# A change to a kernel

A Trainium2 kernel in raw Bass for eight cores. Each change is traced through the code before it is run; then its result is given, and at the end why.

## The inputs

From the reference program:

~~~python
D_MODEL = 1024
BATCH = 8
SEQ = 2048
DEPTH = 2
HEAD_DIM = 64
CONV_CH = D_MODEL // 4
LRU_WIDTH = D_MODEL // 4
LRU_HEADS = LRU_WIDTH // HEAD_DIM
ATT_WIDTH = D_MODEL // 2
ATT_HEADS = ATT_WIDTH // HEAD_DIM
D_MIX = CONV_CH + LRU_WIDTH + ATT_WIDTH
D_IN_PROJ = 2 * CONV_CH + 2 * LRU_WIDTH + 3 * ATT_WIDTH
IN_SPLITS = (CONV_CH, 2 * CONV_CH, 2 * CONV_CH + LRU_WIDTH, 2 * CONV_CH + 2 * LRU_WIDTH,
             2 * CONV_CH + 2 * LRU_WIDTH + ATT_WIDTH, 2 * CONV_CH + 2 * LRU_WIDTH + 2 * ATT_WIDTH)
CONV_KERNEL = 31
LRU_CONV_KERNEL = 4
LRU_C = 8.0
DILATED_PATTERNS = ((128, 1), (512, 4), (2048, 16))
ROPE_THETA = 10000.0
N_MEM = 256
MEM_HEADS = 4
MEM_HEAD_DIM = D_MODEL // MEM_HEADS
D_FF = 2816
FFN_CONV_KERNEL = 3
EPS = 1e-6
def setup_inputs(seed: int = 0) -> dict:
    key = jax.random.key(seed)
    ks = iter(jax.random.split(key, 40))
    L = DEPTH
    f32 = jnp.float32
    def nrm(shape, fan_in):
        return jax.random.normal(next(ks), shape, f32) * (fan_in ** -0.5)
    def gain(shape):
        return 1.0 + 0.05 * jax.random.normal(next(ks), shape, f32)
    def bias(shape):
        return 0.02 * jax.random.normal(next(ks), shape, f32)
    x = jax.random.normal(next(ks), (BATCH, SEQ, D_MODEL), f32)
    mem = jax.random.normal(next(ks), (BATCH, N_MEM, D_MODEL), f32)
    u = jax.random.uniform(next(ks), (L, LRU_WIDTH), f32, 0.9, 0.999)
    a0 = u ** (1.0 / LRU_C)
    lru_lambda = jnp.log(a0) - jnp.log1p(-a0)
    blk = LRU_WIDTH // LRU_HEADS
    return {
        "x": x,
        "mem": mem,
        "g_mix_pre": gain((L, D_MODEL)),
        "w_in": nrm((L, D_MODEL, D_IN_PROJ), D_MODEL),
        "conv_w": nrm((L, CONV_KERNEL, CONV_CH), CONV_KERNEL),
        "conv_b": bias((L, CONV_CH)),
        "conv_ln_g": gain((L, CONV_CH)),
        "conv_ln_b": bias((L, CONV_CH)),
        "lru_conv_w": nrm((L, LRU_CONV_KERNEL, LRU_WIDTH), LRU_CONV_KERNEL),
        "lru_conv_b": bias((L, LRU_WIDTH)),
        "lru_w_a": nrm((L, LRU_HEADS, blk, blk), blk),
        "lru_b_a": bias((L, LRU_WIDTH)),
        "lru_w_i": nrm((L, LRU_HEADS, blk, blk), blk),
        "lru_b_i": bias((L, LRU_WIDTH)),
        "lru_lambda": lru_lambda,
        "w_out": nrm((L, D_MIX, D_MODEL), D_MIX),
        "g_mix_post": gain((L, D_MODEL)),
        "g_mem_pre": gain((L, D_MODEL)),
        "g_mem_kv": gain((L, D_MODEL)),
        "w_mem_q": nrm((L, D_MODEL, D_MODEL), D_MODEL),
        "w_mem_kv": nrm((L, D_MODEL, 2 * D_MODEL), D_MODEL),
        "w_mem_o": nrm((L, D_MODEL, D_MODEL), D_MODEL),
        "g_mem_post": gain((L, D_MODEL)),
        "g_ffn_pre": gain((L, D_MODEL)),
        "w_up": nrm((L, D_MODEL, 2 * D_FF), D_MODEL),
        "ffn_conv_w": nrm((L, FFN_CONV_KERNEL, 2 * D_FF), FFN_CONV_KERNEL),
        "ffn_conv_b": bias((L, 2 * D_FF)),
        "w_down": nrm((L, D_FF, D_MODEL), D_FF),
        "g_ffn_post": gain((L, D_MODEL)),
    }
~~~

## The kernel

This version passes the check below. Parts that the changes do not touch are left out, as marked.

~~~python
import contextlib
import numpy as np
import concourse.bass as bass
import concourse.mybir as mybir
from concourse.bass_utils import run_bass_kernel_spmd
F32 = mybir.dt.float32
BF16 = mybir.dt.bfloat16
AF = mybir.ActivationFunctionType
ALU = mybir.AluOpType
S = 2048
D = 1024
NL = 2
TB = 512
NTB = 4
NMEM = 256
DFF = 2816
NGC = 22
HT = 1024
# ... lines 19 to 23 left out
for _n, _w in [("g_mix_pre", 8), ("g_mix_post", 8), ("g_mem_pre", 8), ("g_mem_kv", 8), ("g_mem_post", 8),
               ("g_ffn_pre", 8), ("g_ffn_post", 8), ("conv_w", 64), ("conv_b", 2), ("conv_ln_g", 2),
               ("conv_ln_b", 2), ("lru_conv_w", 8), ("lru_conv_b", 2), ("lru_b_a", 2), ("lru_b_i", 2),
               ("lru_lambda", 2), ("ffn_conv_w", 132), ("ffn_conv_b", 44)]:
    PC[_n] = _o
    _o += _w
NPAR = -(-_o // 8) * 8
W_IN_EXT = 2560
SEMAPHORES = ["setup_sp", "setup_pool", "masks", "xin0", "xin1", "xin2", "xin3", "xin4", "sqv", "xst0", "xst1", "xre0", "xre1", "consts", "full", "sq", "rs", "h", "x",
# ... lines 33 to 39 stand in the diff
    return slice(h * HT, (h + 1) * HT)
class Book:
    def __init__(self, handles, past):
        self.handles, self.past = handles, past
        self.count = {s: 0 for s in handles}
        self.spot = {}
        self.seen = {}
        self.bank_of, self.in_bank, self.next_bank, self.held = {}, {}, 0, {}
        self.rings, self.slot_of = {}, {}
    def hit(self, sem, *events, by=1):
        self.count[sem] += by
        for e in events:
            self.spot[e] = (sem, self.count[sem])
        return self.handles[sem], by
    def due(self, engine, *events):
        args = []
        for e in events:
            if self.past is None:
                continue
            sem, value = self.past.spot[e]
            if self.seen.get((engine, sem), 0) < value:
                self.seen[(engine, sem)] = value
                args.append((self.handles[sem], value))
        return args
    def open_tile(self, tile, banks=1, hold=False, at=None):
        b = self.next_bank if at is None else at
        while at is None and b % banks or any(b + i in self.held for i in range(banks)):
            b = (b + 1) % 8
        self.next_bank = (b + banks) % 8
        emptied = []
        for i in range(b, b + banks):
            if i in self.in_bank and ("emptied", self.in_bank[i]) not in emptied:
                emptied.append(("emptied", self.in_bank[i]))
            self.in_bank[i] = tile
            if hold:
                self.held[i] = tile
        self.bank_of[tile] = b
        return b, emptied
    def close_tile(self, tile):
        self.held = {b: t for b, t in self.held.items() if t != tile}
    def bank(self, tile):
        return self.bank_of[tile] if self.past is None else self.past.bank_of[tile]
    def take(self, ring, n, key):
        held = self.rings.setdefault(ring, [])
        i = len(held)
        held.append(key)
        self.slot_of[(ring, key)] = i % n
        return i % n, [held[i - n]] if i >= n else []
    def slot(self, ring, key):
        return (self if self.past is None else self.past).slot_of.get((ring, key), 0)
class Weave:
    def __init__(self):
        self.sides = []
    def add(self, side, delay=0, every=1):
        one = [side, delay, every]
        self.sides.append(one)
        return one
# ... lines 97 to 99 left out
    def tick(self):
        for one in list(self.sides):
            if one[1] > 0:
                one[1] -= 1
            else:
                one[1] = one[2] - 1
                self.step(one)
    def finish(self, *some):
        for one in (some or list(self.sides)):
            while one in self.sides:
                self.step(one)
class Weights:
# ... lines 112 to 120 left out
        self.index = {w: n for n, w in enumerate(self.order)}
        self.asked = 0
    def slot(self, w):
        return self.index[w] % 4
def program(nc, bk, wts, dr, sb, psum):
    ps = [psum[:, b * TB:(b + 1) * TB] for b in range(8)]
    XH, HH, PAR, MSK, MEAN, IDENT, CST = (sb[n] for n in ("XH", "HH", "PAR", "MSK", "MEAN", "IDENT", "CST"))
    SQY, SQX, RS, WS = (sb[n] for n in ("SQY", "SQX", "RS", "WS"))
    WV, VS, GW, CSN, RT, QT, KT, VR, PP, P2, OS, R2, CA = (
        sb[n] for n in ("WV", "VS", "GW", "CSN", "RT", "QT", "KT", "VR", "PP", "P2", "OS", "R2", "CA"))
    UPB, STG, X4, TAPS, EYE, SGT, AC, BG, BX = (sb[n] for n in ("UPB", "STG", "X4", "TAPS", "EYE", "SGT", "AC", "BG", "BX"))
# ... lines 132 to 138 stand in the diff
        c = PC[name] + i
        return PAR[:, l, c:c + 1]
    def pair(b):
        return psum[:, b * TB:b * TB + HT]
    def yf(h, c):
        return YFH[h][:, c, :] if c < 4 else YFX[h][:, c - 4, :]
    def mixed(kc):
        return CA[:, kc, :] if kc < 2 else (BG[:, kc - 2, :] if kc < 4 else QT[:, kc - 4, :])
# ... lines 147 to 154 left out
    def pe_stat_y(pe, nm):
        tile = ("norm", nm)
        b, emptied = bk.open_tile(tile, 2, hold=True)
        for c in range(8):
            for w in bk.due("pe", ("consts",), ("sq", nm, c), *(emptied if c == 0 else [])):
                pe.wait_ge(*w)
            for tq in range(2):
                mm = pe.matmul(ps[b + tq], MEAN, SQY[:, bk.slot("sqy", (nm, c)), tbs(tq)], start=c == 0, stop=c == 7)
            mm.then_inc(*bk.hit("full", ("sq_used", nm, c), *([("full", tile)] if c == 7 else [])))
            yield
        bk.close_tile(tile)
    def pe_stat_x(pe, nm):
        tile = ("norm", nm)
        b, emptied = bk.open_tile(tile, 2, hold=True)
        for c in range(8):
            for tq in range(2):
                for w in bk.due("pe", ("consts",), ("sq", nm, c, tq), *(emptied if c == 0 else [])):
                    pe.wait_ge(*w)
                pe.matmul(ps[b + tq], MEAN, SQX[:, bk.slot("sqx", (nm, c, tq)), :], start=c == 0, stop=c == 7).then_inc(
                    *bk.hit("full", ("sq_used", nm, c, tq), *([("full", tile)] if c == 7 and tq == 1 else [])))
            yield
        bk.close_tile(tile)
    def act_root(act, nm, width=HT):
        tile = ("norm", nm)
        b = bk.bank(tile)
        slot, prev = bk.take("rs", 2, nm)
        for w in bk.due("act", ("consts",), ("full", tile), *[("rs_used", key) for key in prev]):
            act.wait_ge(*w)
        act.activation(out=RS[:, slot, 0:width], in_=psum[:, b * TB:b * TB + width], func=AF.Ln, bias=EPSAP, scale=1.0).then_inc(
            *bk.hit("rs", ("rs_ln", nm), ("emptied", tile)))
        for w in bk.due("act", ("rs_ln", nm)):
            act.wait_ge(*w)
        act.activation(out=RS[:, slot, 0:width], in_=RS[:, slot, 0:width], func=AF.Exp, scale=-0.5).then_inc(
            *bk.hit("rs", ("rs", nm)))
# ... lines 189 to 191 left out
    def act_pre(act, nm):
        l, kind, h = nm
        for c in range(8):
            for tq in range(2):
                slot, prev = bk.take("sqx", 4, (nm, c, tq))
# ... lines 197 to 200 left out
                act.activation(out=SQX[:, slot, :], in_=XH[h][:, c, tbs(tq)], func=AF.Square).then_inc(
# ... lines 202 to 206 left out
    def dve_first(dve):
        for c in range(8):
# ... lines 209 to 211 left out
            dve.tensor_tensor(out=SQX[:, bk.slot("sqx", (FIRST, c, 1)), :], in0=x, in1=x, op=ALU.mult).then_inc(
# ... lines 213 to 221 left out
    def dve_pre(dve, nm):
        l, kind, h = nm
        for c in range(8):
            for w in bk.due("dve", ("rs", nm), x_made(nm, c), *h_free(nm)):
                dve.wait_ge(*w)
            dve.scalar_tensor_tensor(out=HH[h][:, c, :], in0=XH[h][:, c, :], scalar=par(l, "g_" + kind, c),
                                     in1=RS[:, bk.slot("rs", nm), :], op0=ALU.mult, op1=ALU.mult).then_inc(
                *bk.hit("h", ("h", l, kind, c, h), *([("rs_used", nm)] if c == 7 else [])))
            yield
    def dve_post(dve, nm, src):
        l, kind, h = nm
        def scale(c):
            for w in bk.due("dve", ("rs", nm), ("y", l, kind, h, c)):
                dve.wait_ge(*w)
            dve.scalar_tensor_tensor(out=src(h, c), in0=src(h, c), scalar=par(l, "g_" + kind, c), in1=RS[:, bk.slot("rs", nm), :],
                                     op0=ALU.mult, op1=ALU.mult).then_inc(
                *bk.hit("ynorm", ("ynorm", nm, c), *([("rs_used", nm)] if c == 7 else [])))
        scale(0)
        for c in range(8):
            if c < 7:
                scale(c + 1)
            for w in bk.due("dve", ("ynorm", nm, c), *([("x_back", l, h)] if kind == "mix_post" else [])):
                dve.wait_ge(*w)
            dve.tensor_tensor(out=XH[h][:, c, :], in0=XH[h][:, c, :], in1=src(h, c), op=ALU.add).then_inc(
                *bk.hit("x", ("x", nm, c), ("y_used", l, kind, h, c)))
            yield
    def run(side):
        for _ in side:
            pass
# ... lines 251 to 253 left out
    def by(side, n):
# ... lines 255 to 257 left out
    def pe_proj(pe, tile, w, rhs, events, used=False):
        b, emptied = bk.open_tile(tile)
        s = wts.slot(w)
        for kc in range(8):
            for x in bk.due("pe", *((("w", w), *emptied) if kc == 0 else ()), *events(kc)):
                pe.wait_ge(*x)
            mm = pe.matmul(ps[b], WS[:, s, kc, :], rhs(kc), start=kc == 0, stop=kc == 7)
        mm.then_inc(*bk.hit("full", ("full", tile), *([("w_used", w)] if used else [])))
    def pe_half(pe, tile, w, rhs, events):
        b, emptied = bk.open_tile(tile, 2)
        s = wts.slot(w)
        for tq in range(2):
            for kc in range(8):
                for x in bk.due("pe", *((("w", w), *emptied) if kc + tq == 0 else ()), *events(kc)):
                    pe.wait_ge(*x)
                mm = pe.matmul(ps[b + tq], WS[:, s, kc, :], rhs(kc, tq), start=kc == 0, stop=kc == 7)
        mm.then_inc(*bk.hit("full", ("full", tile), ("w_used", w)))
# ... lines 275 to 281 left out
    def pool_feed(pool, last):
        while wts.asked <= min(last, len(wts.order) - 1):
# ... lines 284 to 287 left out
            pool.dma_start(out=WS[:, n % 4, :, :], in_=w_source(w)).then_inc(*bk.hit("ws%d" % (n % 4), ("w", w), by=16))
# ... lines 289 to 294 left out
        for oc in range(8):
            pe_half(pe, ("y", l, kind, h, oc), (wname, l, h, oc), lambda kc, tq: src(kc)[:, tbs(2 * h + tq)], lambda kc: mixed_made(l, h, kc))
            weave.tick()
    def act_y(act, l, kind, h, oc, dst, before):
        tile = ("y", l, kind, h, oc)
        nm = (l, kind, h)
        slot, prev = bk.take("sqy", 2, (nm, oc))
        for w in bk.due("act", ("full", tile), *[("sq_used", *key) for key in prev]):
            act.wait_ge(*w)
        act.activation(out=SQY[:, slot, :], in_=pair(bk.bank(tile)), func=AF.Square).then_inc(*bk.hit("sq", ("sq", nm, oc)))
        for w in bk.due("act", *before):
            act.wait_ge(*w)
        act.copy(out=dst(h, oc), in_=pair(bk.bank(tile))).then_inc(*bk.hit("y", tile, ("emptied", tile)))
    def act_proj_out(act, weave, l, kind, h, free):
        for oc in range(8):
# ... lines 310 to 317 left out
        for i, (g, tq) in enumerate(GROUPS):
# ... lines 319 to 342 left out
    def pe_v(pe, l, blk):
        tile = ("v", l, blk)
        h, i = blk // 8, blk % 8
        b, emptied = bk.open_tile(tile)
        for kc in range(8):
            for w in bk.due("pe", *((("wv", l), *emptied) if kc == 0 else ()), ("h", l, "mix_pre", kc, h)):
                pe.wait_ge(*w)
            mm = pe.matmul(ps[b], HH[h][:, kc, 128 * i:128 * i + 128], WV[:, kc, :], start=kc == 0, stop=kc == 7)
        mm.then_inc(*bk.hit("full", ("full", tile)))
    def act_project(act, weave, l, h):
# ... lines 353 to 381 left out
        for ch in range(2):
            for tq in range(2):
                tb = 2 * h + tq
                tile = ("a_gate", l, ch, tb)
                before = [("glu", l, *glu_at(4 * h + 2 * ch + tq - 2))] if 4 * h + 2 * ch + tq >= 2 else []
# ... lines 387 to 393 left out
        for tq in range(2):
# ... lines 395 to 400 left out
        for tq in range(2):
# ... lines 402 to 419 left out
        for i, (g, tq) in enumerate(GROUPS):
# ... lines 421 to 482 left out
        n, slot = rotation(h, g, tq, qk)
# ... lines 484 to 520 left out
        for tq in range(2):
# ... lines 522 to 539 left out
        for i, (g, tq) in enumerate(GROUPS):
# ... lines 541 to 555 left out
        sp.dma_start(out=dr["xd"][h, c], in_=XH[h][:, c, :]).then_inc(*bk.hit("xst%d" % h, ("x_stored", l, h), by=16))
# ... lines 557 to 559 left out
    LAST = {20 * p + 7 + 4 * m: (p, m) for p in range(4) for m in range(4)}
# ... lines 561 to 596 left out
        b, emptied = bk.open_tile(tile, 2, at=2 * (t % 2))
# ... lines 598 to 607 left out
        mm.then_inc(*bk.hit("full", ("full", tile)))
# ... lines 609 to 646 left out
        mm.then_inc(*bk.hit("full", ("pv_done", l, u), *([("full", tile), ("full", sums)] if t in LAST else []),
                            *([("v_used", l, p, pat)] if m == 3 and i == 1 else [])))
# ... lines 649 to 677 left out
            mm.then_inc(*bk.hit("full", ("full", tile)))
    def pe_ln(pe, l, tb, kind):
        tile = (kind, l, tb)
        b, emptied = bk.open_tile(tile, at=7)
# ... lines 682 to 685 left out
        mm.then_inc(*bk.hit("full", ("full", tile)))
# ... lines 687 to 697 left out
            mm.then_inc(*bk.hit("full", ("full", tile), *([("lru_full", l, it)] if a else [])))
    def pe_gate(pe, l, it, n):
        ch, hf = it_at(it)
        a, tq = n // 2, n % 2
        tile = ("lru", l, it, n)
        b, emptied = bk.open_tile(tile, at=6)
# ... lines 704 to 706 left out
            *bk.hit("full", ("full", tile), *([("lru_full", l, it)] if n == 3 else [])))
# ... lines 708 to 769 left out
        tile = ("norm", l, tb)
# ... lines 771 to 773 left out
            *bk.hit("rs", ("ln_ln", l, tb), ("emptied", tile)))
# ... lines 775 to 815 left out
        a, tq = n // 2, n % 2
# ... lines 817 to 847 left out
        before = [("lru_full", l, it - 1)] if it % 2 else [("full", ("norm", (l - 1, "ffn_post", 1)))] if it == 0 and l else []
# ... lines 849 to 907 left out
        for at, name in ((8, "lru_b_a"), (10, "lru_b_i"), (12, "conv_ln_g"), (14, "conv_ln_b")):
# ... lines 909 to 944 left out
    def dve_tap(dve, l, it, j):
# ... lines 946 to 948 left out
        if j == 0:
# ... lines 950 to 953 left out
            else:
                before = [("y_used", l - 1, "ffn_post", 1, 7)] if l else []
# ... lines 956 to 997 left out
        for h, c, before in ([(0, c, [("u", l, 3, 3), *[("x4", l, n) for n in (5, 6, 7)]]) for c in range(6)] + [(0, 6, [("cat", l, 1, 2)])] + [(1, c, [("lru_out", l, 3)]) for c in range(4)]
                             + [(0, 7, [("full", ("conv", l, 1, 3))])] + [(1, c, [("full", ("conv", l, 1, 3))]) for c in range(4, 8)]):
# ... lines 1000 to 1003 left out
    def sp_taps(sp, l, n):
        tb, ch = n // 2, n % 2
        before = [("full", ("conv", l, ch_, tb_)) for tb_, ch_ in [((n - 3) // 2, (n - 3) % 2)] if n >= 3]
        for w in bk.due("sp", ("upad", l), *[("glu", l, ch, i) for i in range(tb + 1)], ("h", l, "mix_pre", 7, 1), *stored(l, 1), *before):
            sp.wait_ge(*w)
        for c in range(4):
            for i in range(4):
                at = 2 + i + TB * tb
# ... lines 1012 to 1014 left out
    def sp_values(sp, l, n):
        p, pat = n // 3, (2, 0, 1)[n % 3]
        slot, prev = bk.take("vr", 5, (p, pat)) if l == 0 else (bk.slot("vr", (p, pat)), [((n - 5) // 3, (2, 0, 1)[(n - 5) % 3])] if n >= 5 else [])
        before = [("v_used", l, *key) for key in prev]
# ... lines 1019 to 1032 left out
        sp.dma_start(out=dst.rearrange("p (m r) c -> p m r c", m=4) if pat == 1 else dst, in_=src).then_inc(
            *bk.hit("vr%d" % slot, ("v_in", l, p, pat), by=16))
    def pe_kv_stat(pe, l):
        nm = (l, "kv", 0)
        b, emptied = bk.open_tile(("norm", nm), hold=True)
        for c in range(8):
            for w in bk.due("pe", ("sq", nm, c), *(emptied if c == 0 else [])):
                pe.wait_ge(*w)
            mm = pe.matmul(ps[b][:, 0:NMEM], MEAN, SQX[:, bk.slot("sqx", (nm, c)), 0:NMEM], start=c == 0, stop=c == 7)
# ... lines 1042 to 1044 left out
                    bk.close_tile(("norm", nm))
# ... lines 1046 to 1052 left out
    def pe_kv(pe, l, name, i):
        tile = (name, l, i)
        b, emptied = bk.open_tile(tile)
        for o in range(2):
            oc = 2 * i + o
            for kc in range(8):
                for w in bk.due("pe", *emptied, ("wk", l, name, oc // 2), ("memn", l, kc)):
                    pe.wait_ge(*w)
                mm = pe.matmul(ps[b][:, NMEM * o:NMEM * o + NMEM], WK[:, oc, kc, :], MN[:, kc, :], start=kc == 0, stop=kc == 7)
        mm.then_inc(*bk.hit("full", ("full", tile)))
    def pe_a(pe, l, hd, d):
        tile = ("am", l, hd, d)
        b, emptied = bk.open_tile(tile, 2)
        for dd in range(4):
            for j in (2 * hd, 2 * hd + 1):
                for w in bk.due("pe", *emptied, ("w", ("mq", l, j)), ("km", l, hd)):
                    pe.wait_ge(*w)
                mm = pe.matmul(ps[b + dd // 2][:, NMEM * (dd % 2):NMEM * (dd % 2) + NMEM], w_tile(("mq", l, j))[:, 4 * d + dd, :], KM[:, j, :],
                               start=j % 2 == 0, stop=j % 2 == 1)
        mm.then_inc(*bk.hit("full", ("full", tile), *([("w_used", ("mq", l, j)) for j in (2 * hd, 2 * hd + 1)] if d else [])))
    def pe_b(pe, l, hd, kt):
        tile = ("bm", l, 2 * hd + kt)
        b, emptied = bk.open_tile(tile, 2)
        for n in range(2):
            for j in (2 * hd, 2 * hd + 1):
                for w in bk.due("pe", *emptied, ("w", ("mo", l, j)), ("vm", l, hd)):
                    pe.wait_ge(*w)
                mm = pe.matmul(ps[b + n], VM[:, j, 128 * kt:128 * kt + 128], w_tile(("mo", l, j))[:, 4 * n:4 * n + 4, :].rearrange("p a c -> p (a c)"),
                               start=j % 2 == 0, stop=j % 2 == 1)
        mm.then_inc(*bk.hit("full", ("full", tile), *([("w_used", ("mo", l, j)) for j in (2 * hd, 2 * hd + 1)] if kt else [])))
    def pe_scores_mem(pe, weave, l, h, hd):
        for kt in range(2):
            tile = ("cs", l, h, hd, kt)
            b, emptied = bk.open_tile(tile, 2)
            at = NMEM * hd + 128 * kt
            for tq in range(2):
                for dc in range(8):
                    for w in bk.due("pe", *emptied, ("am", l, hd, dc // 4), ("h", l, "mem_pre", dc, h)):
                        pe.wait_ge(*w)
                    mm = pe.matmul(ps[b + tq], AM[:, dc, at:at + 128], HH[h][:, dc, tbs(tq)], start=dc == 0, stop=dc == 7)
            mm.then_inc(*bk.hit("full", ("full", tile)))
            weave.tick()
    def pe_den_mem(pe, l, h, hd):
        tile = ("cd", l, h, hd)
        b, emptied = bk.open_tile(tile, 2)
        for kt in range(2):
            for tq in range(2):
                for w in bk.due("pe", *emptied, ("pm", l, h, hd, kt)):
                    pe.wait_ge(*w)
                mm = pe.matmul(ps[b + tq], MEAN, PM[:, 2 * hd + kt, tbs(tq)], start=kt == 0, stop=kt == 1)
        mm.then_inc(*bk.hit("full", ("full", tile)))
# ... lines 1104 to 1108 left out
    def pe_y_part(pe, l, h, oc, kcs, b, emptied):
        for tq in range(2):
            for kc in kcs:
                for w in bk.due("pe", *emptied, ("bm", l, kc), ("pn", l, h, kc // 2, kc % 2)):
                    pe.wait_ge(*w)
                mm = pe.matmul(ps[b + tq], BM[:, kc, 128 * oc:128 * oc + 128], PM[:, kc, tbs(tq)], start=kc == 0, stop=kc == 7)
        if kcs[-1] == 7:
            mm.then_inc(*bk.hit("full", ("full", ("y", l, "mem_post", h, oc))))
    def pe_y(pe, weave, l, h):
# ... lines 1118 to 1122 left out
        at = {}
        for oc in range(2):
# ... lines 1125 to 1129 left out
        at[2] = bk.open_tile(("y", l, "mem_post", h, 2), 2, at=bk.bank(("cd", l, h, 3)))
# ... lines 1131 to 1137 left out
        for oc in range(3, 8):
            pe_y_part(pe, l, h, oc, range(8), *bk.open_tile(("y", l, "mem_post", h, oc), 2))
            weave.tick()
    def act_kv_norm(act, l):
        nm = (l, "kv", 0)
        for c in range(8):
            slot, prev = bk.take("sqx", 4, (nm, c))
            for w in bk.due("act", ("memx", l), *[("sq_used", *key) for key in prev]):
                act.wait_ge(*w)
            act.activation(out=SQX[:, slot, 0:NMEM], in_=MT[:, c, :], func=AF.Square).then_inc(*bk.hit("sq", ("sq", nm, c)))
# ... lines 1148 to 1153 left out
    def act_kv(act, l, name, i):
# ... lines 1155 to 1157 left out
        act.copy(out=(KM if name == "km" else VM)[:, 2 * i:2 * i + 2, :].rearrange("p a t -> p (a t)"), in_=ps[bk.bank(tile)]).then_inc(
            *bk.hit(name, (name, l, i), ("emptied", tile)))
    def act_a(act, l, hd, d):
        tile = ("am", l, hd, d)
        for w in bk.due("act", ("full", tile)):
            act.wait_ge(*w)
        act.copy(out=AM[:, 4 * d:4 * d + 4, NMEM * hd:NMEM * hd + NMEM], in_=pair(bk.bank(tile)).rearrange("p (a t) -> p a t", a=4)).then_inc(
            *bk.hit("am", ("am", l, hd, d), ("emptied", tile)))
    def act_b_mem(act, l, kc):
        tile = ("bm", l, kc)
        for w in bk.due("act", ("full", tile)):
            act.wait_ge(*w)
        act.copy(out=BM[:, kc, :], in_=pair(bk.bank(tile))).then_inc(*bk.hit("bm", ("bm", l, kc), ("emptied", tile)))
    def act_s(act, weave, l, h):
        for hd in range(4):
            for kt in range(2):
# ... lines 1174 to 1176 left out
                act.activation(out=PM[:, 2 * hd + kt, :], in_=pair(bk.bank(tile)), func=AF.Exp, scale=1.0 / 16.0).then_inc(
# ... lines 1178 to 1181 left out
    def act_den_mem(act, l, h, hd):
# ... lines 1183 to 1186 left out
        act.activation(out=DN[:, n % 2, :], in_=pair(bk.bank(tile)), func=AF.Ln, scale=float(D)).then_inc(
            *bk.hit("den", ("den_ln", l, h, hd), ("emptied", tile)))
        for w in bk.due("act", ("den_ln", l, h, hd)):
            act.wait_ge(*w)
        act.activation(out=DN[:, n % 2, :], in_=DN[:, n % 2, :], func=AF.Exp, scale=-1.0).then_inc(*bk.hit("den", ("den", l, h, hd)))
    def dve_kv_norm(dve, l):
        nm = (l, "kv", 0)
        for c in range(8):
            for w in bk.due("dve", ("rs", nm), ("memx", l)):
                dve.wait_ge(*w)
            dve.scalar_tensor_tensor(out=MN[:, c, :], in0=MT[:, c, :], scalar=par(l, "g_mem_kv", c), in1=RS[:, bk.slot("rs", nm), 0:NMEM],
                                     op0=ALU.mult, op1=ALU.mult).then_inc(*bk.hit("memn", ("memn", l, c), *([("rs_used", nm)] if c == 7 else [])))
    def dve_share(dve, l, h, hd):
        for kt in range(2):
# ... lines 1201 to 1203 left out
            dve.tensor_tensor(out=p, in0=p, in1=DN[:, hd % 2, :], op=ALU.mult).then_inc(*bk.hit("pn", ("pn", l, h, hd, kt)))
    def pool_wk(pool, l, name, i, *before):
        for w in bk.due("pool", *before):
            pool.wait_ge(*w)
        oc = 2 * i + 8 * (name == "vm")
        pool.dma_start(out=WK[:, 2 * i:2 * i + 2, :, :], in_=dr["w_mkv"][l, oc:oc + 2].rearrange("a p k c -> p a k c")).then_inc(
            *bk.hit("wk%d" % i, ("wk", l, name, i), by=16))
    def pool_cross(pool, l):
# ... lines 1212 to 1215 left out
        for i in range(2):
            for w in bk.due("pool", ("full", ("y", l, "mix_post", 1, 7))):
                pool.wait_ge(*w)
            pool.dma_start(out=WQ[:, 2 * i:2 * i + 2, :, :], in_=dr["w_mq"][l, 4 + 2 * i:6 + 2 * i].rearrange("a p k c -> p a k c")).then_inc(
# ... lines 1220 to 1224 left out
        for i in range(2):
            for w in bk.due("pool", ("y_used", l, "mix_post", 1, 4 + i)):
                pool.wait_ge(*w)
            pool.dma_start(out=WO[:, 2 * i:2 * i + 2, :, :], in_=dr["w_mo"][l, 4 + 2 * i:6 + 2 * i].rearrange("a p k c -> p a k c")).then_inc(
# ... lines 1229 to 1231 left out
    DOWN = [(0, 0), (1, 0), (0, 1), (1, 1)] + [(oc, part) for oc in range(2, 8) for part in range(2)]
    HG = NGC // 2
# ... lines 1234 to 1236 left out
        for gc, which in UP:
# ... lines 1238 to 1240 left out
    def pe_down(pe, weave, l, h):
        at = {}
        for n, (oc, part) in enumerate(DOWN):
            tile = ("y", l, "ffn_post", h, oc)
            b, emptied = at.get(oc) or bk.open_tile(tile, 2)
            at[oc] = (b, [])
            n += len(DOWN) * h
            for tq in range(2):
                for i in range(HG):
                    gc = HG * part + i
                    for w in bk.due("pe", ("wd", l, n), *emptied, ("g", l, h, gc)):
                        pe.wait_ge(*w)
                    mm = pe.matmul(ps[b + tq], WD[:, n % 3, i, :], G[:, gc, tbs(tq)], start=gc == 0, stop=gc == NGC - 1)
# ... lines 1254 to 1259 stand in the diff
            tile = ("up", l, h, gc, which)
            b = bk.bank(tile)
            free = [("g", l, h, gc - 2)] if gc >= 2 else ([("g", l, 0, NGC - 2 + gc)] if h else [])
            for w in bk.due("act", ("full", tile), *free):
                act.wait_ge(*w)
            if h == 0:
                act.copy(out=FIX[:, cc, 0:2], in_=psum[:, b * TB + HT - 2:b * TB + HT]).then_inc(*bk.hit("halo", ("halo", l, cc)))
            out = conv_buf(gc, which)
            if h:
                for w in bk.due("act", ("fix", l)):
                    act.wait_ge(*w)
                for t in range(2):
                    act.activation(out=out[:, t:t + 1], in_=psum[:, b * TB + t:b * TB + t + 1], func=AF.Identity, bias=FIX[:, cc, t:t + 1],
                                   scale=par(l, "ffn_conv_w", 3 * cc + 2))
            act.activation(out=out[:, 2 * h:HT], in_=psum[:, b * TB + 2 * h:b * TB + HT], func=AF.Identity, bias=par(l, "ffn_conv_b", cc),
                           scale=par(l, "ffn_conv_w", 3 * cc + 2)).then_inc(*bk.hit("ug", ("ug", tile)))
# ... lines 1276 to 1279 left out
    def act_gelu(act, l, h, gc):
        for w in bk.due("act", ("conv", ("up", l, h, gc, 0))):
            act.wait_ge(*w)
        act.activation(out=conv_buf(gc, 0), in_=conv_buf(gc, 0), func=AF.Gelu_apprx_tanh).then_inc(*bk.hit("gelu", ("gelu", l, h, gc)))
    def act_down(act, weave, l, h):
        for oc in range(8):
            act_y(act, l, "ffn_post", h, oc, yf, yf_free(l, h, oc))
            weave.tick()
# ... lines 1288 to 1291 left out
    def dve_up(dve, weave, l, h):
        for gc, which in UP:
# ... lines 1294 to 1299 left out
            dve.scalar_tensor_tensor(out=out[:, 1:HT], in0=psum[:, b * TB:b * TB + HT - 1], scalar=par(l, "ffn_conv_w", 3 * cc + 1),
                                     in1=out[:, 1:HT], op0=ALU.mult, op1=ALU.add).then_inc(*bk.hit("tap", ("tap", tile)))
            for w in bk.due("dve", ("tap", tile)):
                dve.wait_ge(*w)
            dve.scalar_tensor_tensor(out=out[:, 2:HT], in0=psum[:, b * TB:b * TB + HT - 2], scalar=par(l, "ffn_conv_w", 3 * cc),
                                     in1=out[:, 2:HT], op0=ALU.mult, op1=ALU.add).then_inc(
                *bk.hit("tap", ("conv", tile), ("emptied", tile)))
            weave.tick()
    def dve_fix(dve, l):
# ... lines 1309 to 1314 left out
        dve.tensor_tensor(out=FIX[:, :, 0], in0=FIX[:, :, 0], in1=w0, op=ALU.mult).then_inc(*bk.hit("fix", ("fix_a", l)))
# ... lines 1316 to 1318 left out
        dve.tensor_tensor(out=FIX[:, :, 0], in0=FIX[:, :, 0], in1=FIX[:, :, 2], op=ALU.add).then_inc(*bk.hit("fix", ("fix_b", l)))
# ... lines 1320 to 1323 left out
        ins.then_inc(*bk.hit("fix", ("fix", l)))
    def pool_wd(pool, l, n):
        oc, part = DOWN[n % len(DOWN)]
        if n == 0:
            before = [("full", ("y", l, "mem_post", 1, 7))]
        else:
            before = [("wd_used", l, n - 3)] if n >= 3 else []
        for w in bk.due("pool", *before):
            pool.wait_ge(*w)
        pool.dma_start(out=WD[:, n % 3, :, :], in_=dr["w_dn"][l, oc, :, HG * part:HG * part + HG, :]).then_inc(
            *bk.hit("wd%d" % (n % 3), ("wd", l, n), by=16))
    def pool_product(pool, l, h, gc):
        before = []
        if gc == 0:
            before = [("full", ("y", l, "ffn_post", 0, 7))] if h else []
# ... lines 1339 to 1358 stand in the diff
            weave = Weave()
            for l in range(NL):
                for h in range(2):
                    pe_project(pe, weave, l, h)
                pe_mix(pe, l)
                weave.add(pe_stat_y(pe, (l, "mix_post", 0)), 1)
                kv = weave.add(pe_kv_stat(pe, l), 4)
                pe_proj_out(pe, weave, l, "out", "mix_post", 0, mixed)
                weave.finish(kv)
                weave.add(pe_stat_y(pe, (l, "mix_post", 1)), 1)
# ... lines 1369 to 1389 left out
                weave.add(pe_stat_x(pe, (l, "ffn_pre", 0)), 3)
                pe_s(pe, weave, l, 1)
                pe_y(pe, weave, l, 1)
                weave.finish()
                weave.add(pe_stat_x(pe, (l, "ffn_pre", 1)), 6, 3)
                pe_up(pe, weave, l, 0)
                weave.finish()
                weave.add(pe_stat_y(pe, (l, "ffn_post", 0)), 1)
                pe_down(pe, weave, l, 0)
                if l + 1 < NL:
# ... lines 1400 to 1408 stand in the diff
            for l in range(NL):
                for h in range(2):
                    act_project(act, weave, l, h)
                act_mix(act, l)
                weave.add(act_kv_norm(act, l), 3)
                act_proj_out(act, weave, l, "mix_post", 0, lambda c: [])
                weave.finish()
                act_root(act, (l, "mix_post", 0))
                weave.add(act_pre(act, (l, "mem_pre", 0)), 2)
# ... lines 1418 to 1442 left out
                act_proj_out(act, weave, l, "mem_post", 1, lambda c: [("y_used", l, "mem_post", 0, c)] if c >= 4 else [])
                weave.finish()
                weave.add(act_root_side(act, (l, "mem_post", 1)), 1)
                weave.add(act_pre(act, (l, "ffn_pre", 1)), 5, 3)
                act_up(act, weave, l, 0)
                weave.finish()
                act_down(act, weave, l, 0)
                weave.add(act_root_side(act, (l, "ffn_post", 0)), 1)
                if l + 1 < NL:
# ... lines 1452 to 1459 stand in the diff
            dve.memset(CST[:, 0:1], EPS)
            dve.memset(CST[:, 1:2], 1.0)
            for w in bk.due("dve", ("par",)):
                dve.wait_ge(*w)
            dve.memset(MEAN, 1.0 / D).then_inc(*bk.hit("consts", ("consts",)))
            for l in range(NL):
                for h in range(2):
                    dve_project(dve, weave, l, h)
# ... lines 1468 to 1485 left out
                run(pre)
                weave.add(dve_post(dve, (l, "mem_post", 1), yt), 3, 3)
                dve_up(dve, weave, l, 0)
                weave.finish()
                dve_fix(dve, l)
                run(dve_pre(dve, (l, "ffn_pre", 1)))
                weave.add(dve_post(dve, (l, "ffn_post", 0), yf), 3, 4)
                dve_up(dve, weave, l, 1)
# ... lines 1494 to 1500 stand in the diff
                pool_project(pool, l)
                pool_cross(pool, l)
                for h in range(2):
                    pool_ffn(pool, l, h)
        @block.sync
        def _(sp):
            for l in range(NL):
                sp.dma_start(out=PAR[:, l, :], in_=dr["par"][l]).then_inc(*bk.hit("setup_sp", ("par",), by=16))
            for c in range(8):
                sp.dma_start(out=XH[0][:, c, :], in_=dr["xT"][c * 128:(c + 1) * 128, hts(0)]).then_inc(
                    *bk.hit("xin%d" % (c // 2), ("x_in", 0, c // 2), by=16))
            for l in range(NL):
                for c in range(8 if l else 0):
                    sp_store_x(sp, l, 0, c)
# ... lines 1515 to 1532 stand in the diff
    xb = put("XA", [128, 8, HT], F32, xa)
    ha = put("XB", [128, 8, HT], F32, xb)
    o = put("HA", [128, 8, HT], BF16, ha)
    o = put("HB", [128, 8, HT], BF16, o)
    t["XH"], t["HH"] = [t["XA"], t["XB"]], [t["HA"], t["HB"]]
    o = put("PAR", [128, NL, NPAR], F32, o)
    o = put("MEAN", [128, 128], BF16, o)
    o = put("CST", [128, 24], F32, o)
# ... lines 1541 to 1595 left out
    put("WK", [128, 8, 8, 128], BF16, o)
    o = put("BM", [128, 8, D], BF16, o)
    put("DN", [128, 2, HT], F32, o)
    o = put("G", [128, NGC, HT], BF16, z)
    o = put("YFX0", [128, 4, HT], F32, o)
    o = put("WD", [128, 3, NGC // 2, 128], BF16, o)
    put("YFX1", [128, 4, HT], F32, o)
    o = put("GT", [128, 2, HT], F32, o)
# ... lines 1604 to 1609 stand in the diff
    dr = {}
    for name, shape in (("xT", [D, S]), ("memT", [D, NMEM]), ("par", [NL, 128, NPAR]), ("w_in", [NL, W_IN_EXT // 128, 128, 8, 128]),
                        ("gw", [NL, 4, 128, 128]), ("w_out", [NL, 8, 128, 8, 128]), ("w_mq", [NL, 8, 128, 8, 128]),
                        ("w_mkv", [NL, 16, 128, 8, 128]), ("w_mo", [NL, 8, 128, 8, 128]), ("w_up", [NL, 2 * NGC, 128, 8, 128]),
                        ("w_dn", [NL, 8, 128, NGC, 128]), ("cos", [128, S]), ("sin", [128, S]), ("msk", [128, 3 * TB]),
                        ("ident", [128, 160])):
        dr[name] = nc.dram_tensor(name, shape, F32, kind="ExternalInput").ap()
    dr["vd"] = nc.dram_tensor("vd", [4, S, 128], BF16).ap()
    dr["xd"] = nc.dram_tensor("xd", [2, 8, 128, HT], F32).ap()
    dr["outT"] = nc.dram_tensor("outT", [D, S], F32, kind="ExternalOutput").ap()
    with contextlib.ExitStack() as es:
        sb = sbuf_map(nc)
        psum = es.enter_context(nc.psum_tensor("psum", [128, 8 * TB], F32))
        handles = {s: es.enter_context(nc.semaphore("s_" + s)) for s in SEMAPHORES}
        bk = Book(handles, past)
# ... lines 1625 to 1644 left out
def _prep_shared(inp):
# ... lines 1646 to 1649 left out
        for base in (1024, 1536):
# ... lines 1651 to 1655 left out
    par = np.zeros((NL, 128, NPAR), np.float32)
# ... lines 1657 to 1683 left out
        "par": par, "w_in": tile_w(w_in_ext), "gw": gw, "w_out": tile_w(f(inp["w_out"])), "w_mq": np.ascontiguousarray(f(inp["w_mem_q"]).transpose(0, 2, 1)).reshape(NL, 8, 128, 8, 128),
        "w_mkv": tile_w(f(inp["w_mem_kv"])), "w_mo": f(inp["w_mem_o"]).reshape(NL, 8, 128, 8, 128), "w_up": tile_w(f(inp["w_up"])),
        "w_dn": tile_w(f(inp["w_down"])), "cos": cosT, "sin": sinT, "msk": msk,
# ... lines 1687 to 1702 left out
~~~

## The check

Each version is built for the chip and then run in the instruction-level simulator with its race detector on. The run must end, and the outputs must be finite and agree with the reference within bounds. A version can fail by a data race, a semaphore race, a deadlock, NaN or inf, wrong values, a read of memory that it has not written, or a refusal by the build. The simulator fills memory that was never written with NaN and refuses most reads of bytes that still belong to an earlier tile. The race detector takes semaphore waits and drains, with what follows from them, as order. Queue order serves between TensorE's matmuls and transposes, except in the row-tile case below; on another engine it does not order a compute instruction's write after an earlier compute instruction's read, whatever the distance. It also counts as data races, when nothing orders them, two engines on one PSUM bank and 32-partition quadrant, reads included; two matmuls from different row tiles of one tiling mode into one bank and quadrant; and two Pool instructions in which different Q7 cores both read or both write the same 16 partitions, the cores being counted from each operand's start partition. A wait on an engine's compute instruction covers its earlier compute instructions. Most reads of SBUF or PSUM bytes last written under another tensor's name are refused, padding included.

## Change 1, to the kernel above

~~~diff
--- before.py
+++ after.py
@@ -33,7 +33,7 @@
               "y", "ynorm", "ws0", "ws1", "ws2", "ws3", "wv", "gw", "csn0", "csn1", "rope", "rot", "mv0", "mv1", "mv2", "mv3", "xf0", "xf1", "xf2", "vs", "vd0", "vd1",
               "vr0", "vr1", "vr2", "vr3", "vr4", "pexp", "pmask", "o_out", "rinv", "attn", "diag", "glu_s", "glu", "conv", "ln", "silu",
               "bx", "bg", "lam", "lamv", "u", "ub", "gate", "decay", "beta", "a2", "sqp", "lru", "memx", "memn", "km", "vm", "pm",
-              "den", "pn", "am", "bm", "wk0", "wk1", "wk2", "wk3", "wq0", "wq1", "wo0", "wo1", "ug", "halo", "tap", "gelu", "fix", "g", "wd0", "wd1", "wd2", "out"]
+              "den", "pn", "am", "bm", "wk0", "wk1", "wk2", "wk3", "wq0", "wq1", "wo0", "wo1", "ug", "halo", "tap", "gelu", "fix", "g", "wd0", "wd1", "wd2", "wl0", "wl1", "wl2", "wl3", "wl4", "wl5", "wl6", "wl7", "outa", "out"]
 def tbs(tb):
     return slice(tb * TB, (tb + 1) * TB)
 def hts(h):
@@ -132,7 +132,7 @@
     UBS, US, T1S, T2S, T3S = (sb[n] for n in ("UBS", "US", "T1S", "T2S", "T3S"))
     SQ = SQY.rearrange("p a t -> p (a t)").rearrange("p (a t) -> p a t", a=4)
     MT, MN, KM, VM, AM, BM, PM, DN, WK, WQ, WO = (sb[n] for n in ("MT", "MN", "KM", "VM", "AM", "BM", "PM", "DN", "WK", "WQ", "WO"))
-    G, WD, GT, UU, YFX, FIX = (sb[n] for n in ("G", "WD", "GT", "UU", "YFX", "FIX"))
+    G, WD, GT, UU, YFX, FIX, WL = (sb[n] for n in ("G", "WD", "GT", "UU", "YFX", "FIX", "WL"))
     YFH = [HH[h].rearrange("p c t -> p (c t)").bitcast(F32).rearrange("p (c t) -> p c t", c=4) for h in range(2)]
     EPSAP, ONEAP = CST[:, 0:1], CST[:, 1:2]
     def par(l, name, i=0):
@@ -1254,6 +1254,73 @@
             mm.then_inc(*bk.hit("full", ("wd_used", l, n), *([("full", tile)] if part else [])))
             if part:
                 weave.tick()
+    LASTN = [(NL - 1, "ffn_post", 1, tq) for tq in range(2)]
+    def pe_stat_last(pe, tq):
+        nm = LASTN[tq]
+        tile = ("norm", nm)
+        b, emptied = bk.open_tile(tile, hold=True)
+        for c in range(8):
+            for w in bk.due("pe", ("sq", nm, c), *(emptied if c == 0 else [])):
+                pe.wait_ge(*w)
+            pe.matmul(ps[b], MEAN, SQY[:, bk.slot("sqy", (nm, c)), 0:TB], start=c == 0, stop=c == 7).then_inc(
+                *bk.hit("full", ("sq_used", nm, c), *([("full", tile)] if c == 7 else [])))
+            yield
+        bk.close_tile(tile)
+    def pe_down_last(pe, weave):
+        l = NL - 1
+        for tq in range(2):
+            at = {}
+            for oc, part in DOWN:
+                tile = ("y", l, "ffn_post", 1, oc, tq)
+                b, emptied = at.get(oc) or bk.open_tile(tile)
+                at[oc] = (b, [])
+                for gc in range(HG * part, HG * part + HG):
+                    for w in bk.due("pe", ("wl", oc), *emptied, ("g", l, 1, gc)):
+                        pe.wait_ge(*w)
+                    mm = pe.matmul(ps[b], WL[oc][:, gc, :], G[:, gc, tbs(tq)], start=gc == 0, stop=gc == NGC - 1)
+                if part:
+                    mm.then_inc(*bk.hit("full", ("full", tile)))
+                    weave.tick()
+                    if oc == 0:
+                        weave.add(pe_stat_last(pe, tq), 1)
+        weave.finish()
+    def act_down_last(act, weave):
+        l = NL - 1
+        for tq in range(2):
+            nm = LASTN[tq]
+            for oc in range(8):
+                tile = ("y", l, "ffn_post", 1, oc, tq)
+                slot, prev = bk.take("sqy", 2, (nm, oc))
+                for w in bk.due("act", ("full", tile), *[("sq_used", *key) for key in prev]):
+                    act.wait_ge(*w)
+                act.activation(out=SQY[:, slot, 0:TB], in_=ps[bk.bank(tile)], func=AF.Square).then_inc(*bk.hit("sq", ("sq", nm, oc)))
+                act.copy(out=yf(1, oc)[:, tbs(tq)], in_=ps[bk.bank(tile)]).then_inc(*bk.hit("y", tile, ("emptied", tile)))
+                weave.tick()
+            if tq == 0:
+                weave.add(act_last_root(act, tq), 1)
+        weave.finish()
+        act_root(act, LASTN[1], TB)
+    def act_last_root(act, tq):
+        act_root(act, LASTN[tq], TB)
+        yield
+    def dve_post_last(dve, tq):
+        l = NL - 1
+        nm = LASTN[tq]
+        def scale(c):
+            for w in bk.due("dve", ("rs", nm), ("y", l, "ffn_post", 1, c, tq)):
+                dve.wait_ge(*w)
+            y = yf(1, c)[:, tbs(tq)]
+            dve.scalar_tensor_tensor(out=y, in0=y, scalar=par(l, "g_ffn_post", c), in1=RS[:, bk.slot("rs", nm), 0:TB],
+                                     op0=ALU.mult, op1=ALU.mult).then_inc(
+                *bk.hit("ynorm", ("ynorm", nm, c), *([("rs_used", nm)] if c == 7 else [])))
+        scale(0)
+        for c in range(8):
+            if c < 7:
+                scale(c + 1)
+            for w in bk.due("dve", ("ynorm", nm, c)):
+                dve.wait_ge(*w)
+            dve.tensor_tensor(out=XH[1][:, c, tbs(tq)], in0=XH[1][:, c, tbs(tq)], in1=yf(1, c)[:, tbs(tq)], op=ALU.add).then_inc(
+                *bk.hit("x", ("x", nm, c)))
     def act_up(act, weave, l, h):
         for gc, which in UP:
             cc = gc + NGC * which
@@ -1339,20 +1406,39 @@
         for w in bk.due("pool", ("gelu", l, h, gc), ("conv", ("up", l, h, gc, 1)), *before):
             pool.wait_ge(*w)
         pool.tensor_tensor(out=G[:, gc, :], in0=conv_buf(gc, 0), in1=conv_buf(gc, 1), op=ALU.mult).then_inc(*bk.hit("g", ("g", l, h, gc)))
+    def pool_wl(pool, oc):
+        if oc < 2:
+            before = [("y_used", NL - 1, "ffn_post", 0, 3)]
+        elif oc == 2:
+            before = [("wd_used", NL - 1, n) for n in range(len(DOWN) - 3, len(DOWN))]
+        elif oc < 5:
+            before = [("y_used", NL - 1, "ffn_post", 0, 7)]
+        else:
+            before = [("out", 0, 4)]
+        for w in bk.due("pool", *before):
+            pool.wait_ge(*w)
+        pool.dma_start(out=WL[oc], in_=dr["w_dn"][NL - 1, oc]).then_inc(*bk.hit("wl%d" % oc, ("wl", oc), by=16))
     def pool_ffn(pool, l, h):
         nd = len(DOWN)
+        last = (l, h) == (NL - 1, 1)
         for gc in range(NGC):
             n = wts.index[("up", l, h, gc, 0)]
             pool_feed(pool, n + 4)
             if gc:
                 pool_product(pool, l, h, gc - 1)
             pool_feed(pool, n + 5)
-            if gc == 14:
+            if gc == 14 and not last:
                 for n in range(3):
                     pool_wd(pool, l, nd * h + n)
+            if last and gc in (12, 14, 16, 19, 20):
+                pool_wl(pool, (12, 14, 16, 19, 20).index(gc))
         pool_product(pool, l, h, NGC - 1)
-        for n in range(3, nd):
-            pool_wd(pool, l, nd * h + n)
+        if last:
+            for oc in range(5, 8):
+                pool_wl(pool, oc)
+        else:
+            for n in range(3, nd):
+                pool_wd(pool, l, nd * h + n)
     with nc.Block() as block:
         @block.tensor
         def _(pe):
@@ -1400,9 +1486,12 @@
                     weave.add(pe_stat_x(pe, (l + 1, "mix_pre", 0)), 7, 4)
                 pe_up(pe, weave, l, 1)
                 weave.finish()
-                weave.add(pe_stat_y(pe, (l, "ffn_post", 1)), 1)
-                pe_down(pe, weave, l, 1)
-                weave.finish()
+                if l + 1 < NL:
+                    weave.add(pe_stat_y(pe, (l, "ffn_post", 1)), 1)
+                    pe_down(pe, weave, l, 1)
+                    weave.finish()
+                else:
+                    pe_down_last(pe, weave)
         @block.scalar
         def _(act):
             weave = Weave()
@@ -1452,8 +1541,11 @@
                     weave.add(act_pre(act, (l + 1, "mix_pre", 0)), 6, 4)
                 act_up(act, weave, l, 1)
                 weave.finish()
-                act_down(act, weave, l, 1)
-                act_root(act, (l, "ffn_post", 1))
+                if l + 1 < NL:
+                    act_down(act, weave, l, 1)
+                    act_root(act, (l, "ffn_post", 1))
+                else:
+                    act_down_last(act, weave)
         @block.vector
         def _(dve):
             weave = Weave()
@@ -1494,7 +1586,8 @@
                 weave.finish()
                 if l + 1 < NL:
                     run(dve_pre(dve, (l + 1, "mix_pre", 0)))
-            run(dve_post(dve, (NL - 1, "ffn_post", 1), yf))
+            for tq in range(2):
+                dve_post_last(dve, tq)
         @block.gpsimd
         def _(pool):
             for l in range(NL):
@@ -1515,18 +1608,25 @@
                 for h in range(2):
                     sp_project(sp, l, h)
                 sp_mix(sp, l)
-            for h in range(2):
+            for c in range(8):
+                for w in bk.due("sp", ("x", (NL - 1, "ffn_post", 0), c)):
+                    sp.wait_ge(*w)
+                sp.dma_start(out=dr["outT"][c * 128:(c + 1) * 128, hts(0)], in_=XH[0][:, c, :]).then_inc(
+                    *bk.hit("outa" if c < 5 else "out", ("out", 0, c), by=16))
+            for tq in range(2):
                 for c in range(8):
-                    for w in bk.due("sp", ("x", (NL - 1, "ffn_post", h), c)):
+                    for w in bk.due("sp", ("x", LASTN[tq], c)):
                         sp.wait_ge(*w)
-                    sp.dma_start(out=dr["outT"][c * 128:(c + 1) * 128, hts(h)], in_=XH[h][:, c, :]).then_inc(*bk.hit("out", ("out",), by=16))
-            sp.wait_ge(bk.handles["out"], 16 * 16)
+                    sp.dma_start(out=dr["outT"][c * 128:(c + 1) * 128, tbs(2 + tq)], in_=XH[1][:, c, tbs(tq)]).then_inc(*bk.hit("out", ("out", 1, c), by=16))
+            sp.wait_ge(bk.handles["outa"], 5 * 16)
+            sp.wait_ge(bk.handles["out"], 19 * 16)
 def sbuf_map(nc):
     base = -(-nc.sbuf_base // 64) * 64
     t = {}
     def put(name, shape, dtype, offset):
         n = int(np.prod(shape[1:])) * (4 if dtype == F32 else 2)
         t[name] = nc.alloc_sbuf_tensor_at(name, shape, dtype, offset=offset)[:]
+        t[name + "_at"] = offset
         return offset + n
     o = base
     xa = base
@@ -1604,6 +1704,12 @@
     o = put("UU", [128, 2, HT], F32, o)
     o = put("FIX", [128, 2 * NGC, 3], F32, o)
     t["YFX"] = [t["YFX0"], t["YFX1"]]
+    t["WL"] = []
+    for base, n in ((t["HA_at"], 2), (t["WD_at"], 1), (t["YFX0_at"], 2), (xa, 3)):
+        for i in range(n):
+            name = "WL%d" % len(t["WL"])
+            put(name, [128, NGC, 128], BF16, base + i * NGC * 256)
+            t["WL"].append(t[name])
     return t
 def build_once(past):
     nc = bass.Bass("TRN2", target_bir_lowering=False)
~~~

### Trace

1. The diff, hunk by hunk.
- Semaphores: adds `wl0`..`wl7` and `outa`.
- `program` unpacks `WL`.
- New `pe_stat_last`, `pe_down_last`, `act_down_last`, `act_last_root`, `dve_post_last`: the last layer's second half goes in two 512-column passes, one bank per y tile, using SQY, RS, `yf(1, c)` and XH[1].
- `pool_wl` and `pool_ffn`: eight whole down weights replace the WD ring for (l, h) = (1, 1).
- PE, ACT and DVE main blocks call the new routines.
- SP: outputs split by half and pass, on `outa` and `out`.
- `sbuf_map`: records `_at` offsets and lays WL0..7 over HA, WD, YFX0 and XA.

2. Sizes of the overlays. One WL tile is 22*128*2 = 5632 bytes per partition.
- WL0,1 at HA take 11264 of 16384.
- WL2 at WD takes 5632 of 3*11*256 = 8448.
- WL3,4 at YFX0 take 11264 of 16384.
- WL5..7 at XA take 16896 of 32768.
No region grows. The loop variable `base` is rebound, but `xa` was kept separately. All offsets remain even, so bf16 alignment holds.

3. Are the old owners of the bytes finished?
- HA holds `yf(0, 0..3)` as fp32, 4096 bytes each, so WL0,1 touch c = 0, 1, 2. The wait is `("y_used", NL - 1, "ffn_post", 0, 3)`, hit by the add of c = 3, which follows the adds of 0..2 on the same semaphore. Older PE reads of HH[0] precede the y tiles' `full`, then ACT's `y`, then this add. Nothing refills HH[0], since `dve_pre` for `l + 1` is guarded.
- WD: `wd_used` for n = 13, 14, 15 covers slots 1, 2, 0. `len(DOWN)` is 16, and h = 0 uses n = 0..15, so these are the last users.
- YFX0: `y_used` c = 7 covers c = 4..7.
- XA: bytes 0..16895 are c = 0..4 (c = 4 begins at 16384). The wait is `("out", 0, 4)`.

4. Can the XA wait pass early, with five DMAs in flight on one semaphore? c = 0..4 all go to `outa`, five times 16, and event ("out", 0, 4) has value 80, the total. No other DMA hits `outa`, so 80 means all five have landed, which matches the Trainium skill's DMA page: only a full increment shows that data has landed. Chunks c = 5..7 lie at 20480 upward, outside WL7's end at 16896. That is the line-up that makes the separate semaphore sufficient.
Final waits: `outa` 80; `out` gets 3 + 16 = 19 DMAs, 304 = 19*16. The counts agree.

5. DMA legality. `WL[oc]` is [128, 22, 128] bf16, and `dr["w_dn"][1, oc]` is [128, 22, 128] fp32. A casting DMA must be issued from GpSimd, by the Trainium skill's DMA page, and `pool.dma_start` is. PE reads after `("wl", oc)`, each on its own semaphore, reading under the WL name that was written.

6. Does ACT's missing `yf_free` matter? `act_down_last` copies into `yf(1, oc)` with only the `full` wait in front.
- oc < 4 is HB, read as HH[1] by the h = 1 up matmuls. ACT has waited on a later `full`, and PE matmuls complete in program order, so those reads are over.
- oc >= 4 is YFX1, put at the same `o` as GT and UU (8192 + 8192 = 16384 bytes). The `conv_buf` buffers there are read by Pool's `tensor_tensor`. PE's y tile oc = 0 waits `("g", l, 1, gc)` for gc 0..10 in part 0 and 11..21 in part 1 before its `full`. So all 22 products are done before ACT's first copy. The products themselves waited on `gelu` and `conv`, so ACT's and DVE's accesses there are over too.
The dropped waits are implied.

7. PSUM banks, by hand, relative to the first bank 0. tq = 0: oc0→0, oc1→1, oc2→2. The stat is added after the tick of oc0, oc1's tick uses the delay, and oc2's tick opens norm0→3, held. Then oc3→4, oc4→5, oc5→6, oc6→7, oc7→0 after `emptied` of oc0. tq = 1: oc0→1, oc1→2, oc2 skips held 3→4. At oc2's tick norm0 closes and norm1 opens→5; oc3→6, oc4→7, oc5→0, oc6→1, oc7→2. Every reuse carries `("emptied", tile)`, hit by ACT's copy, which follows its Square of the same bank. Bank 3 is not reopened. The first openings wait on `emptied` of the up tiles, or whatever `in_bank` names. `start` fires once per bank, at gc == 0, and part 0 of oc0 and oc1 sit in separate banks, so interleaving does not clear a partial sum.

8. Can PE and ACT block each other?
- PE's norm0: c = 0 at oc2, c = 5 at oc7, c = 6 at tq1's oc0, c = 7 at oc1. Each c needs `sq` from a y tile already issued.
- ACT's Square of c needs `sq_used` of c - 2: oc7 needs c = 5, issued at oc7's tick. tq1 oc0 needs norm0 c = 6, issued right after that tile's matmuls. tq1 oc1 needs c = 7, issued at its own tick.
- `act_last_root` has delay 1: oc0's tick counts it down, oc1's tick runs it; it waits for norm0's c = 7, issued already without awaiting anything later from ACT.
- norm1: c = 0 at oc2, c = 5 at oc7, then `finish` gives 6 and 7. Closes.

9. SQY and RS. The ring entry before LASTN[0] oc0 and oc1 is ((1, "ffn_post", 0), 6) and 7; the event ("sq_used", nm, c) is what `pe_stat_y` hits. Writes and reads are both 0:512. RS is written 0:512 and read 0:512. `rs_used` is hit at scale(7) in `dve_post_last`; LASTN[1]'s slot waits on the user two earlier, `ffn_post` 0 on the visible order, long past. The root calls between are partly left out.

10. DVE and SP indexing. `XH[1][:, c, tbs(tq)]` uses local columns 0..1023; the DMA destination `tbs(2 + tq)` is 1024..2047. ACT writing tq 1 of `yf(1, c)` and DVE reading tq 0 are disjoint. The scale waits `("y", ..., c, tq)` and `rs`, and the add waits `ynorm`.

11. Pool stalls: could `pool_wl` in the product loop starve the up phase? `dve_post` for `ffn_post` 0 steps at ticks 3 + 4c of `dve_up`: c = 3 at tick 15, c = 7 at tick 31, about gc 7 and gc 15 if UP alternates halves (UP is left out). Pool's waits sit at gc 12 and gc 19, after products 11 and 18 and feeds to n + 5. DVE's item at gc 15 needs ACT, which needs `g` of gc 13, already issued. WL5..7 come after product 21 and need SP's stores of XH[0], which need only DVE. No cycle appears.

12. The removed WD loads for n >= 16 have no remaining waiter, since PE's last half uses only `wl`. Other printed users of layer events name l - 1 = 0.

13. Weighing. No fault was reached. The riskiest new access is WL5..7 over live XA, closed by `before = [("out", 0, 4)]` on `outa` with value 80; next is the copy into YFX1 over GT and UU, closed by the `("g", l, 1, gc)` waits. The unseen lines (Weave.step, UP, yf_free) leave some doubt. The version is forecast to pass.

Verdict before the run: it passes the check (chance of passing: 88 in 100).

### Result

The version passed the check. It also gave the right result on a Trainium2 chip.

## Why change 1 passed

A near version failed with a semaphore race:

~~~text
SemaphoreRace: Pool (I-21328) waits for semaphore $203 s_out >= 80, which can be met by SP (I-22117) (incremented it to 16), SP (I-22119) (incremented it to 32), SP (I-22121) (incremented it to 48), SP (I-22123) (incremented it to 64), SP (I-22125) (incremented it to 80) and also by SP (I-22123) (incremented it to 64), SP (I-22125) (incremented it to 80), SP (I-22127) (incremented it to 96), SP (I-22129) (incremented it to 112), SP (I-22131) (incremented it to 128): on hardware the wait may pass after either.
~~~

From that version to this one:

~~~diff
--- before.py
+++ after.py
@@ -34,5 +34,5 @@
               "vr0", "vr1", "vr2", "vr3", "vr4", "pexp", "pmask", "o_out", "rinv", "attn", "diag", "glu_s", "glu", "conv", "ln", "silu",
               "bx", "bg", "lam", "lamv", "u", "ub", "gate", "decay", "beta", "a2", "sqp", "lru", "memx", "memn", "km", "vm", "pm",
-              "den", "pn", "am", "bm", "wk0", "wk1", "wk2", "wk3", "wq0", "wq1", "wo0", "wo1", "ug", "halo", "tap", "gelu", "fix", "g", "wd0", "wd1", "wd2", "wl0", "wl1", "wl2", "wl3", "wl4", "wl5", "wl6", "wl7", "out"]
+              "den", "pn", "am", "bm", "wk0", "wk1", "wk2", "wk3", "wq0", "wq1", "wo0", "wo1", "ug", "halo", "tap", "gelu", "fix", "g", "wd0", "wd1", "wd2", "wl0", "wl1", "wl2", "wl3", "wl4", "wl5", "wl6", "wl7", "outa", "out"]
 def tbs(tb):
     return slice(tb * TB, (tb + 1) * TB)
@@ -1612,5 +1612,6 @@
                 for w in bk.due("sp", ("x", (NL - 1, "ffn_post", 0), c)):
                     sp.wait_ge(*w)
-                sp.dma_start(out=dr["outT"][c * 128:(c + 1) * 128, hts(0)], in_=XH[0][:, c, :]).then_inc(*bk.hit("out", ("out", 0, c), by=16))
+                sp.dma_start(out=dr["outT"][c * 128:(c + 1) * 128, hts(0)], in_=XH[0][:, c, :]).then_inc(
+                    *bk.hit("outa" if c < 5 else "out", ("out", 0, c), by=16))
             for tq in range(2):
                 for c in range(8):
@@ -1618,5 +1619,6 @@
                         sp.wait_ge(*w)
                     sp.dma_start(out=dr["outT"][c * 128:(c + 1) * 128, tbs(2 + tq)], in_=XH[1][:, c, tbs(tq)]).then_inc(*bk.hit("out", ("out", 1, c), by=16))
-            sp.wait_ge(bk.handles["out"], 24 * 16)
+            sp.wait_ge(bk.handles["outa"], 5 * 16)
+            sp.wait_ge(bk.handles["out"], 19 * 16)
 def sbuf_map(nc):
     base = -(-nc.sbuf_base // 64) * 64
~~~

The easiest place to break is the overlay of WL5..7 on XA. `pool_wl` writes them from `xa` upward, 3 × 5632 = 16896 bytes per partition. The output DMAs of XH[0] read those bytes: chunk c starts at 4096·c, so c = 0 to 4 overlap and c = 5 starts at 20480. Pool waits on `before = [("out", 0, 4)]`.

The line that keeps it right is `*bk.hit("outa" if c < 5 else "out", ("out", 0, c), by=16)`. Only those five DMAs count on `outa`, so 80 is its total and can be reached only when all five have completed.

In the near version all eight went to `out`. Its message says `s_out >= 80` can be met by SP's first five increments, or by I-22123 to I-22131 without the first three. By the counts in the message and the order of SP's loop, those first five are c = 0 to 4, and I-22127 to I-22131 are c = 5 to 7.

The rule comes from the message, and the Trainium skill's DMA page agrees: DMAs in flight sharing a semaphore can fill one another's count. On the chip, WL could then overwrite unsent output (not run). The final waits keep their sum: 5·16 + 19·16 = 384 = 24·16.

The trace in hindsight. The forecast was right. Step 4 decided it: five DMAs of 16 give 80, the whole total of `outa`, and step 2's 16896 bytes against 20480 shows why five chunks are enough. Steps 7 and 8 recount correctly, given the unprinted Weave.step. Step 6 rested partly on the unprinted conv_buf and yf_free, step 9 on left-out root calls, and step 11 on the unprinted UP. The simulator pass settles these doubts for its checks; the chip run adds a right result, without proving the absence of a rare race.

To carry over. When a load is placed over a buffer that several outgoing DMAs still read, check that every increment of the semaphore it waits on that the wait does not count is ordered after the wait or after the increments that the wait counts. Match the byte span of the overlay to exactly the DMAs that are counted.
